# A change to a kernel

A Trainium2 kernel in Tile. Each change is traced through the code before it is run; then its result is given, and at the end why.

## The inputs

From the reference program:

~~~python
D_MODEL = 1024
BATCH = 1
SEQ = 512
DEPTH = 2
GRID_W = 64
CTX_LEN = 256
N_MIXERS = 3
CHUNK = 128
NORM_EPS = 1e-6
RET_HEADS = 4
RET_QK_DIM = 256
RET_V_DIM = 512
RET_QK_WIDTH = RET_HEADS * RET_QK_DIM
RET_WIDTH = RET_HEADS * RET_V_DIM
ROPE_BASE = 10000.0
GM_WIDTH = 2 * D_MODEL
GM_GROUPS = 8
RW_HEAD = 64
RW_WIDTH = D_MODEL
RW_HEADS = RW_WIDTH // RW_HEAD
RW_LORA = 64
RW_LNX_EPS = 64e-5
N_RET = len(range(0, DEPTH, N_MIXERS))
N_GM = len(range(1, DEPTH, N_MIXERS))
N_RW = len(range(2, DEPTH, N_MIXERS))
kernel_name = 'hybrid_retention_gmlp_rwkv7_prefix_dit'
F32 = jnp.float32
~~~

The reference program's inputs, by name, type and shape:

~~~text
x: float32 [1, 512, 1024]
c: float32 [1, 1024]
ctx: float32 [1, 256, 1024]
c_ctx: float32 [1024]
ada_w: float32 [2, 1024, 3072]
ada_b: float32 [2, 3072]
norm_g: float32 [2, 1024]
final_g: float32 [1024]
ret_w_in: float32 [1, 1024, 6144]
ret_decay: float32 [1, 2, 4]
ret_w_out: float32 [1, 2048, 1024]
gm_w_in: float32 [1, 1024, 6144]
gm_vnorm_g: float32 [1, 2048]
gm_w_s: float32 [1, 8, 128, 128]
gm_b_s: float32 [1, 8, 128]
gm_w_out: float32 [1, 2048, 1024]
rw_mu: float32 [0, 6, 1024]
rw_w_rkvg: float32 [0, 4, 1024, 1024]
rw_w0: float32 [0, 2, 1024]
rw_w1: float32 [0, 2, 1024, 64]
rw_w2: float32 [0, 2, 64, 1024]
rw_a0: float32 [0, 2, 1024]
rw_a1: float32 [0, 2, 1024, 64]
rw_a2: float32 [0, 2, 64, 1024]
rw_k_k: float32 [0, 1024]
rw_k_a: float32 [0, 1024]
rw_r_k: float32 [0, 16, 64]
rw_lnx_g: float32 [0, 1024]
rw_lnx_b: float32 [0, 1024]
rw_w_out: float32 [0, 1024, 1024]
~~~

## The kernel

This version passes the check below. Parts that the changes do not touch are left out, as marked.

~~~python
from contextlib import ExitStack
import concourse.bass as bass
import concourse.tile as tile
from concourse import mybir
from concourse._compat import with_exitstack
F32 = mybir.dt.float32
F32R = mybir.dt.float32r
AF = mybir.ActivationFunctionType
ALU = mybir.AluOpType
AX = mybir.AxisListType
P = 128
D = 1024
KT = D // P
SEQ = 512
CTX = 256
HEADS = 4
NT = SEQ // P
NC_T = CTX // P
NK = NT + NC_T
EPS = 1e-6
XW = SEQ + (NT - 1) * P
CW = SEQ + (NC_T - 1) * P
TW = XW + CW
HS = 256
N_WARM = 10
NOSYNC = mybir.DependencyInfo(mybir.DependencyClass.NoSync, mybir.DependencyReason.DATA)
def f32(ap):
    return ap.bitcast(F32)
class Queue:
    def __init__(self, tc, engine):
        self.tc, self.engine, self.kept, self.pinned = tc, engine, False, False
        self.last = self.recent = None
    def fence(self):
        self.last = self.recent
    def __getattr__(self, name):
        op = getattr(self.engine, name)
        def call(*args, **kw):
            made = op(*args, **kw)
            ins = getattr(made, "ins", made)
            before = self.recent if self.pinned else self.last
            if before is not None:
                self.tc.add_manual_dep(ins, before.name, NOSYNC, reason="order of the text")
            self.recent = ins
            if self.kept:
                self.last = ins
            return made
        return call
@with_exitstack
def hybrid_kernel(ctx, tc, xT_d, cT_d, cv_d, sv_d, rows_d, ada0_d, adag_d, w_d, rope_d, dec_d, ws_d, id_d, out_d):
    nc = tc.nc
    pe, act, dve, sp = (Queue(tc, e) for e in (nc.tensor, nc.scalar, nc.vector, nc.sync))
    sb = ctx.enter_context(tc.tile_pool(name="sb", bufs=1))
    ps = ctx.enter_context(tc.tile_pool(name="ps", bufs=8, space=bass.MemoryType.PSUM))
    dram = ctx.enter_context(tc.tile_pool(name="dram", bufs=1, space=bass.MemoryType.DRAM))
    def st(shape, tag, dt=F32, bufs=1, name=None):
        return sb.tile(shape, dt, tag=tag, name=name or tag, bufs=bufs)
    T2 = 11
    HL = 4
    def lay(sizes, bufs=1):
        for tag, n in sizes.items():
            st([P, n // 4], tag, name="lay", bufs=bufs)
    lay({"ones": 512, "sv": 448, "ident": 512, "eps": 4, "cpad": 1024, "root": 4, "lg": 32, "gs0": 64, "sh0": 64,
         "sq0": 16, "sq1": 16, "sq2": 16, "rs0": 1024, "rs1": 1024, "rs2": 1024, "shb": 16, "gate0": 32, "gs1": 32,
         "sh1": 32, "shs": 16, "la": 32, "lb": 32, "lc": 32, "sum0": 16, "sum1": 16, "bns": 768, "mv": 32, "rv": 16})
# ... lines 65 to 68 left out
    lay({"s0": 4096, "s2": 4096, "s3": 4096, "rope": 4096, "w6": 4096, "g2": 4096, "hl0": 8320})
    lay({"t2": 2048}, T2)
    lay({"hl1": 8320, "hl2": 8320, "hl3": 8320})
    lay({"w0": 4096, "w1": 4096, "w2": 4096, "w3": 4096, "w7": 4096, "g0": 4096, "g1": 4096, "dec": 4 * TW})
    hls = [0]
    def hl_tile(moves=False):
        i = hls[0] % HL
        hls[0] += 1
        t = st([P, 2080], f"hl{i}", F32R, name="hl")
        o = 32 if moves != (i % 2 == 1) else 0
        return t[:, o:o + 2048].rearrange("p (a n) -> p a n", a=2)
    def t2(name, shape=(P, 512), dt=F32):
        return st(list(shape), "t2", dt, bufs=T2, name=name)
    def pt(shape=(P, 512), tag="ps"):
        return ps.tile(list(shape), F32, tag=tag, name="pst", bufs=6 if tag == "ps" else 2)
    mm = pe.matmul
    def mm3(out, l, r, first, last):
        (lh, ll), (rh, rl) = l, r
        mm(out, ll, rh, start=first, stop=False, skip_group_check=True)
        mm(out, lh, rl, start=False, stop=False, skip_group_check=True)
        mm(out, lh, rh, start=False, stop=last, skip_group_check=True)
    def split(hl, src, late=None):
        h, l = hl
        act.copy(h, src)
        low = lambda: dve.tensor_tensor(l, src, f32(h), ALU.subtract)
        if late is None:
            low()
        else:
            late.append(low)
    def spill(dst, src):
        nc.gpsimd.dma_start(dst, src)
    def load(dst, src):
        sp.dma_start(dst, src)
    USES = {"B11": ("11",), "B12": ("12",), "T1": ("12", "11"), "T2": ("22", "11"), "B21": ("21",), "T3": ("22", "12"),
            "B22": ("22",), "T4": ("21", "11")}
    AT = {"B11": "11", "B12": "12", "T1": "11", "T2": "11", "B21": "21", "T3": "12", "B22": "22", "T4": "21"}
    WITH = {"B11": "A11", "B21": "A12", "T1": "S1", "T2": "S2", "B22": "S4", "T3": "S3", "T4": "A22"}
    PAIRED = ("B11", "B21", "T1", "T2", "B22", "T3", "T4")
    SINGLE = ("B11", "T1", "T2", "B21", "T3", "B22", "T4")
    class Stream:
        def __init__(self):
            self.items, self.loads, self.raws, self.left, self.tiles = [], [], {}, {}, {}
            self.free, self.stage, self.done, self.sent, self.at = [], 0, 0, 0, -1
            self.gate = self.limit = self.cap = None
            self.summed = set()
        def quad(self, q, names, place=None):
            for name in names:
                self.item(q, name, place)
        def item(self, q, name, place=None):
            self.items.append((q, name, USES[name], AT[name], place))
        def single(self, q, name="plain"):
            self.items.append((q, name, ("w",), "w", None))
        def load(self, key, slots, stage, parts):
            self.loads.append((key, slots, stage, parts))
        def pump_n(self, n):
            self.cap = self.sent + n
            self.pump()
        def pump(self):
            while self.sent < (self.cap or len(self.loads)):
# ... lines 128 to 132 left out
                r = st([P, 1024], ok[0], name="raw")
                for dst, src in parts:
                    load(dst(r), src)
                self.raws[key] = r
                self.left[key] = [ok[0], sum(it[0] == key[0] and key[1] in it[2] for it in self.items)]
# ... lines 138 to 154 left out
        def begin(self):
            q, name, uses, at, place = self.items[self.done]
            self.pump()
            r, hl = self.raws[q, at], hl_tile()
            self.tiles[self.done] = hl
            self.done += 1
            return hl, r, lambda: self.drop(q, uses)
        def sum(self, n):
            if n >= len(self.items) or n in self.summed:
                return
            q, name, uses, at, place = self.items[n]
            if name[0] not in ("T", "gated") or any((q, u) not in self.raws for u in uses):
                return
            self.summed.add(n)
            raw = lambda u: self.raws[q, u]
            r = raw(at)
            if name[0] == "gated":
                g = self.gate[:, name[1]:name[1] + 512].unsqueeze(1).to_broadcast([P, 2, 512])
                rr = r.rearrange("p (e n) -> p e n", e=2)
                dve.tensor_tensor(rr, rr, g, ALU.mult)
            else:
                dve.tensor_tensor(r, raw(uses[0]), raw(uses[1]), ALU.subtract)
        def drop(self, q, uses):
            for u in uses:
                e = self.left[q, u]
                e[1] -= 1
                if not e[1]:
                    self.free.append(e[0])
            self.pump()
        def get(self, ahead=2):
            self.at += 1
            self.upto(self.at + 1 + ahead)
            return self.tiles.pop(self.at)
    Q = Stream()
    W = [f"w{i}" for i in range(7)]
    Q.free += W + ["g0"]
    def narrow_parts(a, b, kh):
        return [(lambda r, s=s: r[:, s * 512:s * 512 + 512], w_d[t][:, kh * 512:kh * 512 + 512]) for s, t in enumerate((a, b))]
    def wide_parts(base, kh, nh):
        return [(lambda r, c=c: r[:, c * 512:c * 512 + 512].rearrange("p (k n) -> p k n", k=2),
                 w_d[base + 2 * kh + c].rearrange("p (k n) -> p k n", k=2)[:, :, nh * HS:nh * HS + HS]) for c in range(2)]
    def parts_of(q, u):
        kind, i = q[0], q[1]
        kh, nh = int(u[0]) - 1, int(u[1]) - 1
        if kind == "kq":
            b = 16 * i + (0 if nh else 2)
            return narrow_parts(b, b + 1, kh)
        if kind == "vz":
            return wide_parts(16 * i + (8 if nh else 4), kh, q[2])
        if kind == "v1":
            return wide_parts(64 + 4 * i, kh, nh)
        return narrow_parts(80 + 2 * i + nh, 96 + 2 * i + nh, kh)
    RAWS = ("11", "12", "22", "21")
    QUADS = (("kq", 0), ("vz", 0, 0), ("vz", 0, 1), ("vz", 1, 0), ("vz", 1, 1), ("kq", 1), ("vz", 2, 0), ("vz", 2, 1),
             ("kq", 2), ("vz", 3, 0), ("kq", 3), ("vz", 3, 1))
    PLAIN = ("B11", "B12", "B21", "B22")
# ... lines 211 to 224 left out
    PROJECTED = len(Q.items)
    def place_at(tag):
        return lambda: st([P, 2, 1024], tag, F32R, name="hl_e")
# ... lines 228 to 237 left out
    def add_out(p, js=range(4)):
        for j in js:
            q = ("o", 4 * p + j)
            h = j // 2 * 512
            Q.single(q, ("gated", h) if p == 3 else "plain")
            Q.load((q, "w"), W, 2, [(lambda r, e=e: r[:, 512 * e:512 * e + 512], w_d[112 + 4 * p + 2 * (j % 2) + e][:, h:h + 512])
                                    for e in range(2)])
    UZ = 8
# ... lines 246 to 253 left out
    A = {}
    def op(key):
        A[key] = st([P, 2, 4, HS], "o" + key, F32R)
    def keep(key, src, ks=(0, 4)):
        k = slice(*ks)
        split((A[key][:, 0, k, :], A[key][:, 1, k, :]), src[:, k, :])
    inside, inside_t = [], []
    def between_modes():
        pr = pt((P, P))
        mm(pr, ones, ones, start=True, stop=True)
    def features(bank, a, w, fresh, ks=range(4)):
        for kt in ks:
            if kt == 3 and inside:
                inside.pop(0)()
            r = (a[:, 0, kt, :], a[:, 1, kt, :])
            for s in range(2):
                o = s * 512 + kt * P
                mm3(bank[:, s * HS:s * HS + HS], (w[:, 0, o:o + P], w[:, 1, o:o + P]), r, fresh and kt == 0 and s == 0, kt == 3)
    def features_first(bank, a, w, fresh, kt):
        rh, rl = a[:, 0, kt, :], a[:, 1, kt, :]
        for m, r in ((0, rh), (1, rh), (0, rl)):
            for s in range(2):
                o = s * 512 + kt * P
                first = fresh and kt == 0 and (m, s) == (0, 0) and r is rh
                mm(bank[:, s * HS:s * HS + HS], w[:, m, o:o + P], r, start=first, stop=kt == 3, skip_group_check=True)
    def tokens(bank, a, w, fresh, ks=range(4)):
        for kt in ks:
            if kt == 1 and inside_t:
                inside_t.pop(0)()
            r = (w[:, 0, kt * HS:kt * HS + HS], w[:, 1, kt * HS:kt * HS + HS])
            for t in range(2):
                l = (a[:, 0, kt, t * P:t * P + P], a[:, 1, kt, t * P:t * P + P])
                mm3(bank[:, t * HS:t * HS + HS], l, r, fresh and kt == 0 and t == 0, kt == 3)
    class Product:
        def __init__(self, product, done, side=None, z="tm"):
            self.product, self.done, self.side, self.z_tag, self.s = product, done, side, z, {}
        def snap(self, key, bank):
            t = self.s[key] = t2("snap")
            act.copy(t, bank)
        def plus(self, key, bank, name):
            t = self.s.pop(key)
            dve.tensor_tensor(t, bank, t, ALU.add)
            self.done(name, t)
        def beside(self, name, w):
            if self.side is None:
                return
            if name == "B11":
                self.c = pt()
                self.product(self.c, self.side[:, :, 0:4, :], w, True)
            else:
                self.product(self.c, self.side[:, :, 4:8, :], w, False)
                self.done("c", self.c)
        def run(self, name, w):
            if name == "B11":
                self.x = pt()
            elif name == "B21":
                self.y = pt(tag="tm")
            elif name == "T1":
                self.z = pt(tag=self.z_tag)
            bank = getattr(self, {"B21": "y", "T1": "z", "B22": "z"}.get(name, "x"))
            self.product(bank, A[WITH[name]], w, name in ("B11", "B21", "T1"))
# ... lines 315 to 328 left out
            if name in ("B11", "B21"):
                self.beside(name, w)
    pe.kept = True
    ones = st([P, P], "ones")
    dve.memset(ones, 1.0)
    sv = st([P, 112], "sv")
    cv = st([P, KT, 2], "cv")
    ident = st([P, P], "ident")
    eps = st([P, 1], "eps")
    dve.memset(eps, EPS)
    xq = {(t, g): st([P, 4, HS], f"s{2 * t + g}", name="xq") for t in range(2) for g in range(2)}
    cq = [st([P, 4, HS], f"g{2 + g}", name="cq") for g in range(2)]
    def load_x(t):
        for g in range(2):
            load(xq[t, g], xT_d[:, 4 * g:4 * g + 4, t * HS:t * HS + HS])
    ada_w = {}
    ADA_AT = ("oS1", "oS2", "oS4", "oA22", "oS1", "oS2", "oS4", ("w7", "g1"))
    def ada0_load(kb):
        at = ADA_AT[kb]
        if type(at) is str:
            whole = st([P, 2, 1024], at, name="ada_w")
            ada_w[kb] = [whole[:, c] for c in range(2)]
        else:
            ada_w[kb] = [st([P, 1024], tag, name="ada_w") for tag in at]
        for c in range(2):
            load(ada_w[kb][c], ada0_d[2 * kb + c])
    nc.scalar.dma_start(cv, cv_d)
    nc.scalar.dma_start(ident, id_d)
    load_x(0)
    load(sv, sv_d)
# ... lines 359 to 364 left out
    for kb in (2, 3):
        ada0_load(kb)
    warm = pt()
    def fill(n):
        for i in range(n):
            mm(warm[:, :P], ones, ones, start=True, stop=True, skip_group_check=True)
    fill(N_WARM)
    adab0 = sv[:, 0:32].rearrange("p (s k r) -> p s k r", s=2, r=2)
# ... lines 373 to 379 left out
    dve.memset(cpad, 0.0)
    act.kept = dve.kept = True
    root = st([P, 1], "root")
    act.activation(root, eps, AF.Silu)
# ... lines 384 to 407 left out
    def half_rows(src, g, t):
        for i in range(2):
            pq = pt()
            for k in range(4):
                pe.transpose(pq[:, k * P:k * P + P], src[:, k, i * P:i * P + P], ident)
            if i == 0:
                act.activation(t2("junk0"), pq, AF.Square, scale=1.0 / 32.0, accum_out=sq[t][:, g, 0:1])
            else:
                dve.bn_stats(bnx[:, t, g, :], pq)
    def inverse(t, then=None):
        s, mv = sq[t], mvx[:, t, :]
        dve.bn_aggr(mv, bnx[:, t, :, :])
        dve.scalar_tensor_tensor(s[:, 1, 1:2], mv[:, 0:1], mv[:, 0:1], mv[:, 1:2], ALU.mult, ALU.add)
        dve.tensor_tensor(s[:, 1, 0:1], s[:, 0, 0:1], s[:, 1, 0:1], ALU.add)
        act.activation(s[:, 1, :], s[:, 1, :], AF.Sqrt, bias=eps, scale=1.0)
        if then:
            then()
        dve.reciprocal(s[:, 1, :], s[:, 1, :])
    def spread(t):
        pr = pt((P, HS), tag="tm")
        for i in range(2):
            mm(pr[:, i * P:i * P + P], sq[t][:, 1, i:i + 1].to_broadcast([P, P]), ident, start=True, stop=True)
        return pr
    def copied(pr, name):
        rs = st([P, HS], name)
        act.copy(rs, pr)
        return rs
    def ada0_mm(kb):
        pa = pt((P, HS), tag="tm")
        rows = ada_w.pop(kb)
        for k in range(KT):
            j = k % 4
            mm(pa[32 * j:32 * j + 32, :], cpad[:, k, :], rows[k // 4][:, j * HS:j * HS + HS], start=(k < 4), stop=(k >= 4))
        e = t2("adae", (P, HS))
        act.copy(e, pa)
        return e
    def ada0_cols(kb, e):
        pq = pt((P, HS), tag="tm")
        for b in range(2):
            pe.transpose(pq[:, b * P:b * P + P], e[:, b * P:b * P + P], ident)
        s = st([P, 2, 2], "ada_s", bufs=2)
        v = pq.rearrange("p (b g r) -> p b r g", b=2, g=4)
        dve.tensor_reduce(s, v[:, :, 0:2, :], axis=AX.X, op=ALU.add)
        dve.tensor_tensor(gs0[:, kb, :], s[:, 0, :], adab0[:, 1, kb, :], ALU.add)
        dve.tensor_tensor(sh0[:, kb, :], s[:, 1, :], adab0[:, 0, kb, :], ALU.add)
        dve.scalar_tensor_tensor(gs0[:, kb, :], gs0[:, kb, :], 1.0, g0[:, kb, :], ALU.add, ALU.mult)
    hc = st([P, 2, KT, HS], "hc", F32R)
    def shifted(f, b, h, l):
        act.activation(h, f, AF.Identity, bias=b, scale=1.0)
        dve.scalar_tensor_tensor(l, f, b, f32(h), ALU.add, ALU.subtract)
    rope = st([P, 2, SEQ], "rope")
    q_d = [[dram.tile([P, 512], F32, name=f"q{h}{t}", tag=f"q{h}{t}") for t in range(2)] for h in range(HEADS)]
    k_d = [[dram.tile([P, 512], F32, name=f"k{h}{t}", tag=f"k{h}{t}") for t in range(2)] for h in range(HEADS)]
    kc_d = [dram.tile([P, 512], F32, name=f"kc{h}", tag=f"kc{h}") for h in range(HEADS)]
    v_d = [[dram.tile([P, 2, 512], F32, name=f"v{h}{t}", tag=f"v{h}{t}") for t in range(2)] for h in range(HEADS)]
    vc_d = [dram.tile([P, 2, 512], F32, name=f"vc{h}", tag=f"vc{h}") for h in range(HEADS)]
    z_d = [[dram.tile([P, 2, 512], F32, name=f"z{h}{t}", tag=f"z{h}{t}") for t in range(2)] for h in range(HEADS)]
    def settled(c):
        t = t2("snap")
        act.copy(t, c)
        return t
    later = []
    def kq_done(h):
        def done(name, c):
            later.append(lambda: kq_finish(h, name, c))
        return done
    def kq_finish(h, name, c):
        if name == "c":
            spill(kc_d[h], c if h == 0 else settled(c))
            return
        th, dst = int(name[0]) - 1, (k_d, q_d)[int(name[1]) - 1]
        sl = slice(th * HS, th * HS + HS)
        two = lambda x: x.rearrange("p (m t) -> p m t", m=2)
        a, b = t2("rope_a"), t2("rope_b")
        for x, w in ((a, 0), (b, 1)):
            dve.tensor_tensor(two(x), two(c), rope[:, w, sl].unsqueeze(1).to_broadcast([P, 2, HS]), ALU.mult)
        dve.tensor_tensor(a[:, 0:HS], a[:, 0:HS], b[:, HS:], ALU.subtract)
        dve.tensor_tensor(a[:, HS:], a[:, HS:], b[:, 0:HS], ALU.add)
        spill(dst[h][th], a)
    def vz_done(h, fh):
        fs = slice(fh * HS, fh * HS + HS)
        def done(name, c):
            if name in ("11", "21", "c"):
                dst = vc_d[h] if name == "c" else v_d[h][int(name[0]) - 1]
                s = c if name == "11" else settled(c)
                spill(dst[:, :, fs], s.rearrange("p (t n) -> p t n", t=2))
                return
            act.activation(c, c, AF.Silu)
            spill(z_d[h][int(name[0]) - 1][:, :, fs], c.rearrange("p (t n) -> p t n", t=2))
        return done
    def project(q):
        if q[0] == "kq":
            return Product(features, kq_done(q[1]), hc)
        return Product(tokens, vz_done(q[1], q[2]), hc)
    f11, f12, f21, f22 = xq[0, 0], xq[0, 1], xq[1, 0], xq[1, 1]
    rs = {}
    NAMES = (("A11", "A12"), ("A21", "A22"))
    AT_S3 = {"A21": "oS3"}
    def come(*what, then=None):
        made = []
        for kb, th in what:
            g, k = divmod(kb, 4)
            r = th // 2
            if r:
                f, h, l = cq[g][:, k, :], hc[:, 0, kb, :], hc[:, 1, kb, :]
            else:
                name = NAMES[th][g]
                if k == 0:
                    A[name] = st([P, 2, 4, HS], AT_S3.get(name, "o" + name), F32R)
                f, h, l = xq[th, g][:, k, :], A[name][:, 0, k, :], A[name][:, 1, k, :]
            dve.scalar_tensor_tensor(f, f, gs0[:, kb, r:r + 1], rs[th], ALU.mult, ALU.mult)
            made.append((f, sh0[:, kb, r:r + 1], h, l))
        if then:
            then()
        for f, b, h, l in made:
            act.activation(h, f, AF.Identity, bias=b, scale=1.0)
        for f, b, h, l in made:
            dve.scalar_tensor_tensor(l, f, b, f32(h), ALU.add, ALU.subtract)
    w0, bank = {}, {}
    def plain(kb, th, nhs=range(2), product=None):
        g = kb // 4
        for nh in nhs:
            if th == 0 and kb % 4 == 0:
                w0[g, nh] = Q.get(ahead=0)
        if th == 2:
            if kb == 0:
                bank["c"] = pt()
            features(bank["c"], hc[:, :, 4 * g:4 * g + 4, :], w0[g, 0], g == 0, (kb % 4,))
            return
        for nh in nhs:
            if kb == 0:
                bank[th, nh] = pt()
            if product:
                product(bank[th, nh], A[NAMES[th][g]], w0[g, nh], g == 0, kb % 4)
            else:
                features(bank[th, nh], A[NAMES[th][g]], w0[g, nh], g == 0, (kb % 4,))
    def cut(tile, k0, k1):
        hl, r, done = tile
        at = lambda x: x.rearrange("p (s k n) -> p s k n", s=2, k=4)[:, :, k0:k1, :]
        h, l = at(hl[:, 0, :]), at(hl[:, 1, :])
        def low():
            dve.tensor_tensor(l, at(r), f32(h), ALU.subtract)
            if k1 == 4:
                done()
        act.copy(h, at(r))
        return low
    half_rows(xq[0, 0], 0, 0)
    fill(2)
    half_rows(xq[0, 1], 1, 0)
    inverse(0)
    es = ada0_mm(0)
    fill(4)
    half_rows(xq[1, 0], 0, 1)
    rs[0] = copied(spread(0), "rs0")
    ada0_cols(0, es)
    w11 = Q.begin()
    def rest_of_x():
        half_rows(xq[1, 1], 1, 1)
        cut(w11, 0, 1)()
    come((0, 0), then=rest_of_x)
    fill(6)
    inverse(1, cut(w11, 1, 2))
    plain(0, 0, (0,), features_first)
    w12 = Q.begin()
    cut(w12, 0, 1)()
    es = ada0_mm(1)
    rs[1] = pr = spread(1)
    come((0, 1), then=lambda: ada0_cols(1, es))
    rs[1] = copied(pr, "rs1")
    plain(0, 0, (1,))
    plain(0, 1, (0,), features_first)
    plain(0, 1, (1,), features_first)
    come((1, 0), (1, 1))
    for w, k0, k1 in ((w12, 1, 2), (w11, 2, 4)):
        cut(w, k0, k1)()
    ada0_load(4)
    Q.pump_n(2)
    for g in range(2):
        load(cq[g], cT_d[:, 4 * g:4 * g + 4, :])
    ada0_load(5)
    plain(1, 0, (0,), features_first)
    es = ada0_mm(2)
    ada0_load(6)
    ada0_load(7)
    load(rope, rope_d)
    plain(1, 1, (0,))
    ada0_cols(2, es)
    come((2, 0), (2, 1))
    cut(w12, 2, 4)()
    plain(1, 0, (1,))
    plain(1, 1, (1,))
    es = ada0_mm(3)
    shb = st([P, 4], "shb")
    plain_done = kq_done(0)
    held = {}
    def hold(*keys):
        for key in keys:
            i = len(held)
            if i % 2 == 0:
                two = st([P, 2, 512], f"g{1 + i // 2}", name="held")
            else:
                two = held[i - 1]
            held[i] = two
            act.copy(two[:, i % 2, :], bank[key])
            plain_done(key if key == "c" else f"{key[0] + 1}{key[1] + 1}", two[:, i % 2, :])
    CTX_COME = {4: (0, 1, 2), 5: (3, 4), 6: (5, 6, 7)}
    CTX_PLAIN = {5: (0, 1, 2), 6: (3, 4), 7: (5, 6, 7)}
    for kb in range(2, 8):
        if kb == 3:
            Q.upto(3)
        plain(kb, 0)
        if kb + 1 < 8:
            ada0_cols(kb + 1, es)
            come((kb + 1, 0), (kb + 1, 1))
        if kb == 3:
            half_rows(cq[0], 0, 2)
        if kb in (3, 7):
            Q.upto({3: 4, 7: 6}[kb])
        plain(kb, 1)
        if kb + 2 < 8:
            es = ada0_mm(kb + 2)
        if kb == 2:
            Q.cap = None
            Q.pump()
        if kb == 3:
            half_rows(cq[1], 1, 2)
            inverse(2)
        if kb == 4:
            rs[2] = copied(spread(2), "rs2")
        come(*((k, 2) for k in CTX_COME.get(kb, ())))
        if kb == 6:
            Q.upto(5)
        if kb == 7:
            hold((0, 0), (0, 1), (1, 0), (1, 1))
            op("S1")
            dve.tensor_tensor(f22, f21, f22, ALU.add)
            dve.tensor_tensor(shb, sh0[:, 0:4, 0], sh0[:, 4:8, 0], ALU.add)
            for k in range(4):
                shifted(f22[:, k, :], shb[:, k:k + 1], A["S1"][:, 0, k, :], A["S1"][:, 1, k, :])
        for k in CTX_PLAIN.get(kb, ()):
            plain(k, 2)
    hold("c")
    Q.limit = PROJECTED
    act.kept = dve.kept = False
    def sum_s2():
        op("S2")
        dve.tensor_tensor(f22, f22, f11, ALU.subtract)
        for k in range(4):
            shifted(f22[:, k, :], sh0[:, 4 + k, 0:1], A["S2"][:, 0, k, :], A["S2"][:, 1, k, :])
    def sum_s4():
        op("S4")
        dve.tensor_tensor(f12, f12, f22, ALU.subtract)
        keep("S4", f12)
    def sum_s3():
        op("S3")
        dve.tensor_tensor(f11, f11, f21, ALU.subtract)
        keep("S3", f11)
    spot = [0]
    def bg_raw(tags):
        spot[0] += 1
        return st([P, 1024], tags[spot[0] % len(tags)], name="bg")
    def ada_piece(i, tag, tags):
        a = st([P, D], tag, name="ada_a")
        rows = []
        for k in range(KT + 1):
            if k < KT:
                rows.append(bg_raw(tags))
                load(rows[k], adag_d[8 * i + k])
            if k == 0:
                yield None
                continue
            r, c = rows[k - 1], cpad[:, k - 1, 0:1]
            if k == 1:
                dve.tensor_scalar(a, r, c, None, ALU.mult)
            else:
                dve.scalar_tensor_tensor(a, r, c, a, ALU.mult, ALU.add)
            yield None
        yield a
    def columns(a, dst):
        pr = pt(tag="tm")
        for j in range(2):
            mm(pr[32 * j:32 * j + 32, :], ones[:, 0:32], a[:, j * 512:j * 512 + 512], start=True, stop=True)
        e = t2("cole")
        act.copy(e[0:64, :], pr[0:64, :])
        yield
        pq = pt((P, 4, 64), tag="tm")
        for b in range(4):
            pe.transpose(pq[:, b, :], e[0:64, b * P:b * P + P], ident[0:64, 0:64])
        v = pq.rearrange("p b (j r) -> p r j b", r=32)
        dve.tensor_copy(dst.rearrange("p (j b) -> p j b", j=2), v[:, 0, :, :])
    gate0 = st([P, KT], "gate0")
    gs1 = st([P, KT], "gs1")
    sh1 = st([P, KT], "sh1")
    shs = st([P, 4], "shs")
    def background():
        for i in range(4):
            a = None
            for a in ada_piece(i, *(("g1", ("g2", "g3")) if i < 3 else ("oA22", ("w2", "w3")))):
                if a is None:
                    yield
            yield
            if i == 0:
                yield from columns(a, gate0)
                dve.tensor_tensor(gate0, gate0, gateb0, ALU.add)
            elif i == 1:
                yield from columns(a, sh1)
                dve.tensor_tensor(sh1, sh1, adab1[:, 0, :], ALU.add)
                dve.tensor_tensor(shs, sh1[:, 0:4], sh1[:, 4:8], ALU.add)
            elif i == 2:
                yield from columns(a, gs1)
                dve.tensor_tensor(gs1, gs1, adab1[:, 1, :], ALU.add)
                dve.scalar_tensor_tensor(gs1, gs1, 1.0, g1, ALU.add, ALU.mult)
            else:
                gb = st([P, D], "g1", name="gateb1")
                load(gb, rows_d[0:1, :].partition_broadcast(P))
                yield
                yield
                yield
                for j in range(2):
                    pr = pt(tag="tm")
                    mm(pr, ones, a[:, j * 512:j * 512 + 512], start=True, stop=True)
                    dve.tensor_tensor(gb[:, j * 512:j * 512 + 512], pr, gb[:, j * 512:j * 512 + 512], ALU.add)
                Q.gate = gb
            yield i
    bg = background()
    def aside(work):
        act.pinned = dve.pinned = True
        r = next(work, None)
        act.pinned = dve.pinned = False
        return r
    def step():
        return aside(bg)
    dts = {}
    def decay(h, tags=("w1", "g0")):
        dt = dts[h] = st([P, TW], "dec", name="dt")
        es = []
        for i in range(3):
            for j in range(len(es), min(i + 2, 3)):
                es.append(bg_raw(tags))
                load(es[j], dec_d[2 * j])
            e = es[i]
            act.activation(e[:, 0:512], e[:, 0:512], AF.Exp, scale=lg[:, h:h + 1])
            act.activation(e[:, 512:], e[:, 512:], AF.Exp, scale=lg[:, 4 + h:5 + h])
            n = min(512, max(0, XW - 512 * i))
            o = 512 * i
            if n:
                dve.tensor_tensor(dt[:, o:o + n], e[:, 0:n], e[:, 512:512 + n], ALU.mult)
            if n < 512:
                dve.tensor_tensor(dt[:, o + n:o + 512], e[:, n:512], e[:, 512 + n:], ALU.add)
            if i == 0:
                z = P * (NT - 1)
                dve.tensor_tensor(dt[:, z:z + P], dt[:, z:z + P], ident, ALU.add)
            yield
    qk = {}
    def halves(t):
        h, l = t[:, 0], t[:, 1]
        act.copy(h, f32(l))
        dve.tensor_tensor(l, f32(l), f32(h), ALU.subtract)
    def load_qk(h):
        tags = ("s0", "s1", "s2", "s3", "w4") if h % 2 == 0 else ("rope", "w5", "w6", "g2", "g3")
        srcs = (k_d[h][0], q_d[h][0], k_d[h][1], kc_d[h], q_d[h][1])
        t = []
        for tag, src in zip(tags, srcs):
            t.append(st([P, 2, 2, HS], tag, F32R, name="qk"))
            load(f32(t[-1][:, 1]).rearrange("p a b -> p (a b)"), src)
            if len(t) % 2:
                yield
        for x in t:
            halves(x)
            yield
        qk[h] = (t[1], t[4]), (t[0], t[2]), t[3]
        yield
    wos = {}
    def load_wo(h):
        raws = []
        for c in range(4):
            for j in range(len(raws), min(c + 2, 4)):
                raws.append(st([P, 1024], ("w0", "w7")[j % 2], name="raw"))
                load(raws[j], w_d[16 * h + 12 + j])
            if c == 0:
                yield
            w = hl_tile()
            split((w[:, 0, :], w[:, 1, :]), raws[c])
            wos.setdefault(h, []).append(w)
            yield
    vv = {}
    def load_v(h):
        v = []
        for tag, src in zip(("oA11", "oS1", "oS2"), (*v_d[h], vc_d[h])):
            v.append(st([P, 2, 2, 512], tag, F32R, name="v"))
            load(f32(v[-1][:, 1]), src)
            yield
        z = st([P, NT, 512], "oA12", name="z")
        for t in range(2):
            load(z[:, 2 * t:2 * t + 2, :], z_d[h][t])
        yield
        for x in v:
            halves(x)
            yield
        vv[h] = v, z
        yield
    def popped():
        if later:
            later.pop(0)()
    def drained(gen):
        for _ in gen:
            pass
    two = {q: project(q) for q in pair}
    sums = {("B11", 1): sum_s2, ("T1", 0): sum_s4, ("T2", 0): sum_s3, ("B22", 0): decay_logs}
    inside_t.append(between_modes)
    for name in PAIRED:
        for i, q in enumerate(pair):
            two[q].run(name, Q.get())
            sums.get((name, i), lambda: None)()
        if name not in ("B11", "T1"):
            popped()
    Q.free.remove("g0")
    dec0 = decay(0, ("g0", "s3"))
    pieces = []
    qk0 = load_qk(0)
    v0 = load_v(0)
    for n, q in enumerate(QUADS[3:]):
        pr = project(q)
        if n == 0:
            inside_t.append(between_modes)
        for i, name in enumerate(SINGLE):
            pr.run(name, Q.get())
            if i % 2:
                popped()
            if 2 not in pieces and i not in (2, 4):
                pieces.append(step())
            if n == 5 and i % 2 == 0:
                aside(dec0)
            if n >= 6:
                aside(qk0)
            if n == 8:
                aside(v0)
    while later:
        popped()
    drained(dec0)
    drained(qk0)
    drained(v0)
    acc = st([P, KT, SEQ], "hc", name="acc")
    def attend(h, qs, vs):
        q, k, kc = qk.pop(h)
        v, z = vv.pop(h)
        dt = dts[h]
        og = [st([P, 2, 4, HS], tag, F32R, name="og") for tag in ("oS3", "oS4")]
        steps = [(hf, j) for hf in range(2) for j in range(0, NK, 2)]
        ph, po, pend, due = {}, {}, [], []
        def key(j):
            return (k[j // 2], j % 2) if j < NT else (kc, j - NT)
        def score(hf, j):
            p = pt(tag="tm")
            for o in range(2):
                src, jj = key(j + 1 - o)
                for m in range(2):
                    l = (src[:, 0, m, jj * P:jj * P + P], src[:, 1, m, jj * P:jj * P + P])
                    mm3(p[:, o * HS:o * HS + HS], l, (q[hf][:, 0, m, :], q[hf][:, 1, m, :]), m == 0, m == 1)
            j1 = j + 1
            s0 = hf * HS - P * j1 + P * (NT - 1) if j < NT else XW + hf * HS - P * (j1 - NT) + P * (NC_T - 1)
            base = dt[:, s0:s0 + HS]
            both = bass.AP(base.tensor, base.offset, [base.ap[0], (P, 2), (1, HS)])
            two = lambda x: x.rearrange("p (o t) -> p o t", o=2)
            a = t2("pf")
            dve.scalar_tensor_tensor(two(a), two(p), 1.0 / 16.0, both, ALU.mult, ALU.mult)
            if due:
                dve.fence()
            hl = t2("ph", dt=F32R), t2("pl", dt=F32R)
            split(hl, a)
            ph[hf, j] = hl
        def pv(hf, j):
            if j == 0:
                po[hf] = [pt(), pt()]
            h, l = ph.pop((hf, j))
            src = v[j // 2]
            for jj in range(2):
                for t in range(2):
                    o = (1 - jj) * HS + t * P
                    mm3(po[hf][t], (h[:, o:o + P], l[:, o:o + P]), (src[:, 0, jj, :], src[:, 1, jj, :]),
                        j + jj == 0, j + jj == NK - 1)
            if j == NK - 2:
                finish(hf)
        def finish(hf):
            ss = st([P, 2], "ss", bufs=2)
            for t in range(2):
                act.activation(t2("junk"), po[hf][t], AF.Square, accum_out=ss[:, t:t + 1])
            act.activation(ss, ss, AF.Sqrt, bias=eps, scale=1.0 / 512)
            due.append(lambda: gated(hf, ss))
            if hf == 1:
                due.pop(0)()
        def gated(hf, ss):
            dve.reciprocal(ss, ss)
            gts = []
            for t in range(2):
                g = t2("gt")
                dve.scalar_tensor_tensor(g, po[hf][t], ss[:, t:t + 1], z[:, 2 * hf + t, :], ALU.mult, ALU.mult)
                gts.append(g)
            pend.append((hf, gts))
        def flip():
            hf, gts = pend.pop(0)
            for fp in range(2):
                pq = pt()
                for b in range(2):
                    for t in range(2):
                        o = b * HS + t * P
                        pe.transpose(pq[:, o:o + P], gts[t][:, (2 * fp + b) * P:(2 * fp + b) * P + P], ident)
                src = pq.rearrange("p (b t) -> p b t", b=2)
                split((og[hf][:, 0, 2 * fp:2 * fp + 2, :], og[hf][:, 1, 2 * fp:2 * fp + 2, :]), src)
        LAG = 2
        wo = load_wo(h)
        for i in range(len(steps) + LAG):
            if i < len(steps):
                score(*steps[i])
            if due:
                due.pop(0)()
                aside(qs)
                aside(wo)
            if i >= LAG:
                pv(*steps[i - LAG])
            if due:
# ... lines 929 to 934 left out
            if (h, i) == (0, 2):
                sp.pinned = True
                for c in range(4):
                    load(acc[:, 2 * c:2 * c + 2, :], xT_d[:, 2 * c:2 * c + 2, :])
# ... lines 939 to 944 left out
    def project_out(ws, og, flip, parts, then=None, between=None, prepare=None):
        for hf in range(2):
            sl = slice(hf * HS, hf * HS + HS)
            for c in range(4):
# ... lines 949 to 957 left out
                for mi in range(2):
                    m = 2 * c + mi
                    if between and mi == (hf == 1 and c < 2):
                        between(hf, c)
                    p = pt((P, HS))
                    for kk in range(4):
                        o = kk * 256 + mi * P
# ... lines 965 to 978 left out
    vt_d = [dram.tile([P, NT, HS], F32, name=f"vt{i}", tag=f"vt{i}") for i in range(8)]
    x1_d = [dram.tile([P, 512], F32, name=f"x1{i}", tag=f"x1{i}") for i in range(8)]
    flipped = []
    sums = [st([P, 2, 2], f"sum{hf}", name="sums") for hf in range(2)]
    quarter = {q: st([P, 4, HS], f"s{i}", name="f" + q) for i, q in enumerate(("11", "12", "21", "22"))}
    def half_sum(hf, m):
        if hf == 1:
            sl = slice(hf * HS, hf * HS + HS)
            v = quarter["22"][:, m % 4, :]
            if m < 4:
                act.activation(v, acc[:, m, sl], AF.Copy, scale=gs1[:, m:m + 1])
            else:
                dve.scalar_tensor_tensor(v, acc[:, m, sl], gs1[:, m:m + 1], v, ALU.mult, ALU.add)
    def by_tokens(hf, g):
        for i in range(2):
            t = 2 * hf + i
            pq = pt()
            for k in range(4):
                pe.transpose(pq[:, k * P:k * P + P], acc[:, 4 * g + k, t * P:t * P + P], ident)
            act.activation(t2("junk0"), pq, AF.Square, accum_out=sums[hf][:, g, i:i + 1])
            flipped.append((2 * t + g, pq))
    def residual():
        while flipped:
            i, pq = flipped.pop(0)
            xs = t2("xs")
            act.copy(xs, pq)
            spill(x1_d[i], xs)
    def inverse(hf):
        s = sums[hf]
        dve.tensor_scalar(s[:, 0, :], s[:, 0, :], 1.0 / D, EPS, ALU.mult, ALU.add)
        for i in range(2):
            act.activation(s[:, 1, i:i + 1], s[:, 1, i:i + 1], AF.Sqrt, bias=s[:, 0, i:i + 1], scale=1.0 / D)
        dve.reciprocal(s[:, 1, :], s[:, 1, :])
    def rms(hf):
        pr = pt((P, HS), tag="tm")
        for i in range(2):
            mm(pr[:, i * P:i * P + P], sums[hf][:, 1, i:i + 1].to_broadcast([P, P]), ident, start=True, stop=True)
        rs = st([P, HS], "rs1", name="rs1")
        act.copy(rs, pr)
        act.fence()
        return rs.unsqueeze(1).to_broadcast([P, 4, HS])
    def scaled(f, hf, g, rb):
        dve.tensor_tensor(f, acc[:, 4 * g:4 * g + 4, hf * HS:hf * HS + HS], rb, ALU.mult)
        for k in range(4):
            kk = 4 * g + k
            act.activation(f[:, k, :], f[:, k, :], AF.Identity, bias=sh1[:, kk:kk + 1], scale=gs1[:, kk:kk + 1])
# ... lines 1025 to 1074 left out
    def prepare():
        Q.stage = 2
        Q.free += V1_SLOTS[len(W):] + [w for w in W if w not in Q.free]
        Q.pump()
        Q.upto(FIRST_V1 + 4)
    def turned(hf, c):
        first_half(hf, c)
        if hf == 1 and c >= 2:
            Q.upto(FIRST_V1 + 3 + c)
    project_out(wos.pop(HEADS - 1), og, flip, (), then=half_sum, between=turned, prepare=prepare)
    bns = st([P, NT, 8, 6], "bns")
    def v1_done(cb):
        def done(name, c):
            if name == "21":
                t = t2("snap")
                act.copy(t, c)
                c = t
            th, nh = int(name[0]) - 1, int(name[1]) - 1
            stats.append((th, 2 * cb + nh, c))
            spill(vt_d[2 * cb + nh][:, 2 * th:2 * th + 2, :], c.rearrange("p (t n) -> p t n", t=2))
        return done
    stats = []
    def statistics(n):
        while len(stats) > n:
            th, cb, c = stats.pop(0)
            for t in range(2):
                dve.bn_stats(bns[:, 2 * th + t, cb, :], c[:, t * HS:t * HS + HS])
# ... lines 1102 to 1139 left out
    def yf(f):
        return ys[f % 6] if f < 14 else late_y[f - 14]
    def out1(p, hfs=range(2)):
        for hf in hfs:
            ws = [Q.get() for _ in range(2)]
            settle()
            for t in range(NT):
                last = (p, hf, t) == (3, 1, NT - 1)
                for c in range(2 if last else 1):
                    n = HS if last else 512
                    pr = pt((P, n))
                    for k in range(4):
                        y = yf(4 * p + k)
                        w = ws[k // 2][:, :, k % 2 * 512 + c * n:k % 2 * 512 + c * n + n]
                        mm3(pr, (y[:, 0, t * P:t * P + P], y[:, 1, t * P:t * P + P]), (w[:, 0, :], w[:, 1, :]), k == 0, k == 3)
                    if last:
                        last_part(t, c, pr)
                    else:
                        drain(p, t, hf, pr)
    def drain(p, t, hf, pr):
        h = slice(hf * 512, hf * 512 + 512)
        s = o1[t][:, h]
        if p == 0:
            act.copy(s, pr)
            return
        dve.tensor_tensor(s, pr, s, ALU.add)
        if p == 2:
            dve.tensor_tensor(s, s, Q.gate[:, h], ALU.mult)
            nc.gpsimd.dma_start(s, x1_d[2 * t + hf], accum_op=ALU.add)
        if p == 3:
            final(t, hf, s, h)
    ends = {}
    def final(t, hf, s, h):
        if hf == 0:
            ends[t] = (st([P, 2], "fss", bufs=4), st([P, D], f"w{t}", name="o"))
        ss, o = ends[t]
        act.activation(t2("junk1"), s, AF.Square, accum_out=ss[:, hf:hf + 1])
        if hf == 0:
            dve.tensor_scalar(ss[:, 0:1], ss[:, 0:1], 1.0 / D, EPS, ALU.mult, ALU.add)
# ... lines 1179 to 1187 left out
        load(rows[:, 512:], o[:, 512:])
    def last_part(t, c, pr):
        ss, o = ends[t]
        h = slice(512 + c * HS, 512 + c * HS + HS)
        s = o1[t][:, h]
        dve.tensor_tensor(s, pr, s, ALU.add)
        act.activation(t2("junk1")[:, 0:HS], s, AF.Square, accum_out=ss[:, 1:2])
        if c == 0:
            dve.scalar_tensor_tensor(ss[:, 0:1], ss[:, 1:2], 1.0 / D, ss[:, 0:1], ALU.mult, ALU.add)
# ... lines 1197 to 1208 left out
    def load_vt(i):
        v = vts[i] = st([P, NT, HS], "w7", name="vt")
        load(v, vt_d[i])
    def norm_vt(i):
        for n in range(NT):
            v = vts[i][:, n, :]
            act.activation(v, v, AF.Identity, bias=nm[:, n:n + 1], scale=rv[:, n:n + 1])
    def gate_f(f, pm, mine):
        g = f // 2
        a = t2("ya")
        z1 = t2("yz")
        bb = bsb[:, g * P:g * P + P].unsqueeze(1).to_broadcast([P, NT, P])
        for th in range(2):
            act.activation(z1[:, th * HS:th * HS + HS], mine[th][:, HS:], AF.Silu)
# ... lines 1223 to 1232 left out
    def settle():
        while behind:
            behind.pop(0)()
    def spatial(i, s, pms):
        pm = pms[s] = pt()
        for n in range(NT):
            mm(pm[:, n * P:n * P + P], vts[i][:, n, s * P:s * P + P], wsT[:, i * P:i * P + P], start=True, stop=True)
    for i in range(UZ):
        got, pms = {}, {}
# ... lines 1242 to 1270 left out
    def tiles(w):
        return np.ascontiguousarray(w)
# ... lines 1273 to 1277 left out
    two = lambda v: np.repeat(col(v), 2, axis=1)
# ... lines 1279 to 1295 left out
    def cols(w, n):
        k, m = w.shape
        return w.reshape(k // P, P, m // n, n).transpose(2, 1, 0, 3)
    def narrow(w):
        return cols(w, P).reshape(-1, P, 1024)
    def wide(w):
        t = w.reshape(4, 2, P, 512).transpose(0, 2, 1, 3)
        return t.reshape(4, P, 1024)
# ... lines 1304 to 1320 left out
def _constants():
# ... lines 1322 to 1332 left out
    e2 = np.concatenate([np.maximum(-d, 0), SEQ - sc + p], axis=1)
    m1 = np.concatenate([d >= 0, np.ones((P, CW), bool)], axis=1)
    m2 = np.concatenate([d <= 0, np.ones((P, CW), bool)], axis=1)
    dec = np.zeros((2 * (TW // 512), P, 1024), f)
    for i in range(TW // 512):
# ... lines 1338 to 1341 left out
_ORDER = ["xT", "cT", "cv", "sv", "rows", "ada0", "adag", "w", "rope", "dec", "ws", "id"]
def kernel(**inputs):
# ... lines 1344 to 1352 left out
    for name in _ORDER:
        a = laid[name]
        arrays[f"in_{name}_dram"] = a
        args.append(nc.dram_tensor(f"in_{name}_dram", a.shape, _mybir.dt.from_np(a.dtype), kind="ExternalInput").ap())
    out = nc.dram_tensor("out_0_dram", (SEQ, D), _mybir.dt.float32, kind="ExternalOutput").ap()
# ... lines 1358 to 1362 left out
~~~

## The check

Each version is built for the chip and then run in the instruction-level simulator with its race detector on. The run must end, and the outputs must be finite and agree with the reference within bounds. A version can fail by a data race, a semaphore race, a deadlock, NaN or inf, wrong values, a read of memory that it has not written, or a refusal by the build. The simulator fills memory that was never written with NaN and refuses most reads of bytes that still belong to an earlier tile. Tile gives a tile its slot at its first write; tiles of one tag take their slots in the order in which the code first writes them, while other ready work may be reordered; a deadlock over slots is found when the kernel is built.

## Change 1, to the kernel above

~~~diff
--- before.py
+++ after.py
@@ -683,18 +683,21 @@
                 dve.scalar_tensor_tensor(a, r, c, a, ALU.mult, ALU.add)
             yield None
         yield a
+    def summed(a):
+        pr = pt((P, HS), tag="tm")
+        for j in range(4):
+            mm(pr[32 * j:32 * j + 32, :], ones[:, 0:32], a[:, j * HS:j * HS + HS], start=True, stop=True)
+        e = t2("cole", (P, HS))
+        act.copy(e, pr)
+        return e
     def columns(a, dst):
-        pr = pt(tag="tm")
-        for j in range(2):
-            mm(pr[32 * j:32 * j + 32, :], ones[:, 0:32], a[:, j * 512:j * 512 + 512], start=True, stop=True)
-        e = t2("cole")
-        act.copy(e[0:64, :], pr[0:64, :])
+        e = summed(a)
         yield
-        pq = pt((P, 4, 64), tag="tm")
-        for b in range(4):
-            pe.transpose(pq[:, b, :], e[0:64, b * P:b * P + P], ident[0:64, 0:64])
+        pq = pt((P, 2, P), tag="tm")
+        for b in range(2):
+            pe.transpose(pq[:, b, :], e[:, b * P:b * P + P], ident)
         v = pq.rearrange("p b (j r) -> p r j b", r=32)
-        dve.tensor_copy(dst.rearrange("p (j b) -> p j b", j=2), v[:, 0, :, :])
+        dve.tensor_copy(dst.rearrange("p (j b) -> p j b", j=4), v[:, 0, :, :])
     gate0 = st([P, KT], "gate0")
     gs1 = st([P, KT], "gs1")
     sh1 = st([P, KT], "sh1")
@@ -722,10 +725,13 @@
                 load(gb, rows_d[0:1, :].partition_broadcast(P))
                 yield
                 yield
+                e = summed(a)
                 yield
                 for j in range(2):
                     pr = pt(tag="tm")
-                    mm(pr, ones, a[:, j * 512:j * 512 + 512], start=True, stop=True)
+                    for i in range(2):
+                        r = 64 * j + 32 * i
+                        mm(pr[:, i * HS:i * HS + HS], ones[r:r + 1, :], e[r:r + 1, :], start=i == 0, stop=True, skip_group_check=True)
                     dve.tensor_tensor(gb[:, j * 512:j * 512 + 512], pr, gb[:, j * 512:j * 512 + 512], ALU.add)
                 Q.gate = gb
             yield i
~~~

### Trace

1. The diff, hunk by hunk.
- Hunk 1a adds `summed(a)`: PSUM tile `pr` [128, 256], tag "tm" (bufs 2); four matmuls into partitions 32j..32j+31; SBUF tile `e` "cole" [128, 256], tag "t2"; one `act.copy`.
- Hunk 1b rewrites `columns`: it calls `summed`; `pq` goes from (128, 4, 64) to (128, 2, 128); two full transposes replace four of 64 partitions; the `dst` view goes from j=2 to j=4.
- Hunk 2a adds `e = summed(a)` before the third `yield` of the `i == 3` branch of `background`: one more "tm" tile, one more "t2" tile held over a yield.
- Hunk 2b replaces one K=128, N=512 matmul per `j` with two K=1, N=256 matmuls from partition `r = 64 * j + 32 * i`, both into the same `pr` [128, 512].

2. `summed`, by hand. `a` is [128, 1024], written in `ada_piece` by `dve.tensor_scalar(a, r, c, None, ALU.mult)` and then accumulated. j=0 reads columns 0:256 into partitions 0:32; j=2 reads 512:768 into 64:96; j=3 reads 768:1024 into 96:128. `ones[:, 0:32]` is K=128, M=32, row tile 0 each time; the column tile is 0, 32, 64, 96. Does one `start=True` spoil another? The zero region is the bank times the written quadrants, and each j owns one quadrant with one matmul, so nothing accumulates across them. Writes from different column tiles into one bank, on disjoint partitions, are allowed at the same time. Partition 96 is among the legal tile positions 0/32/64/96. All 128 partitions by 256 columns are written before `act.copy(e, pr)` reads them, so `e` has no unwritten bytes. Result: e[32j + r, c] is the column sum of feature 256j + c, for every r.

3. Transposes in `columns`. b=0 reads e[:, 0:128] and writes pq[:, 0, :], bytes 0..511 of the bank; b=1 reads e[:, 128:256] and writes bytes 512..1023. Both use the whole array with the 128×128 `ident`, loaded by `nc.scalar.dma_start(ident, id_d)`. pq[p, b, q] = e[q, 128b + p]; with q = 32j + r this is feature 256j + 128b + p = (2j + b)·128 + p. The second transpose clears bits, not data, and nothing adds onto the first. The view "p b (j r) -> p r j b" at r=0 has shape [128, 4, 2]; `dst` is [128, 8] viewed as [128, 4, 2], column k = 2j + b. So dst[p, k] holds feature 128k + p. Old form: feature 512j + 128b + p, column 4j + b, again 128k + p. Samples: k=0 is (0,0), k=5 is (2,1) giving 640 + p, k=7 is (3,1) giving 896 + p. `gate0`, `sh1` and `gs1` keep their values.

4. Values in hunk 2b. j=0, i=0: r=0, e[0, :] is features 0:256, broadcast by `ones[0:1, :]` (K=1, M=128) to pr[:, 0:256]. j=0, i=1: r=32, features 256:512 to pr[:, 256:512]. j=1: r=64 and r=96, features 512:768 and 768:1024. These match `gb[:, j * 512:j * 512 + 512]`. Flags: `start=i == 0` clears the written-bits of the whole bank on all four quadrants, since M=128; the i=1 matmul finds columns 256:512 clear and overwrites. Taken in order, the arithmetic equals the old sum.

5. Operand legality in hunk 2b. `ones[r:r + 1, :]` and `e[r:r + 1, :]` start on the same partition, one of 0, 32, 64, 96, which fixes the row tile; the output starts at partition 0. Both inputs are fp32 in SBUF, the output is fp32 in PSUM, 256 columns, inside one bank. Each matmul alone is legal by those rules.

6. Neighbours on TensorE in hunk 2b. Do the two matmuls of one `j` collide? `pr = pt(tag="tm")` is 512 fp32 = 2048 bytes a partition, exactly one bank. i=0 runs in row tile 0 (or 64), i=1 in row tile 32 (or 96). Both write partitions 0..127, so they share all four quadrants of that bank; only the columns differ. The Trainium skill, "PSUM — Partial Sum Buffer", states that different row tiles may not access one bank at the same time, that software has to synchronise them, and that two such writes into one bank × quadrant raised the collision error when measured at four or more fp32 columns; here there are 256. It also warns that a different address in the same bank × quadrant still collides.

7. What stands between the two? In the loop `for i in range(2):` nothing is issued between them. `pe.kept = True` makes `Queue.call` add `self.tc.add_manual_dep(ins, before.name, NOSYNC, ...)`, an edge of class NoSync: it fixes issue order and adds no semaphore. The Trainium skill, "TensorE: Matmul & The Clock Gate", states that matmuls start and end in program order, but also that matmuls in different row groups run concurrently, starting about 4 ns apart; 256 columns stream for over 100 ns. Tile gives two TensorE instructions on one bank queue order only, which suffices except across row tiles. The second matmul needs `ones`, `e` and the slot of `pr`, all already awaited by the first, so it has no wait of its own. `skip_group_check=True` concerns the accumulation group and adds no ordering. The pair at r=0 and r=32 therefore writes one bank unsynchronised, on every schedule, and r=64 with r=96 repeats it.

8. Across `j`: the two `pr` tiles are separate "tm" tiles. If both are live they sit in different banks; if the second reuses the first's slot, it waits for the release after `dve.tensor_tensor(gb[...], pr, ...)`. Either way r=32 and r=64 are kept apart. The `pr` of `summed` is released by `act.copy(e, pr)` before the matmuls that read `e` can start.

9. Slots. In `columns` the order of "tm" and "t2" allocations is unchanged and the tiles are smaller, so tag sizes stay at 2048 bytes. In the `i == 3` branch `summed` adds a "tm" tile whose release needs only the `act.copy` and a free "t2" slot out of 11; `e` stays live over one `yield`. `a` (tag "oA22") is now released one step earlier, after the four matmuls of `summed`. The `step()` calls that drive this branch are not printed, so a slot cycle there cannot be followed from the code; the printed call stops once `2` is in `pieces`.

10. Removed lines. The old `mm(pr, ones, a[...], start=True, stop=True)` waited on the VectorE writes of `a`; that wait moves to `summed`. It was one full-array matmul per bank, which is why the old code had no pair of row tiles in one bank. The old 64-partition transposes all used row tile 0.

11. Weighing. Shapes, indices, flags and first writes close in steps 2 to 5. The fault of steps 6 and 7 is certain on every schedule: two K=1 matmuls from row tiles 0 and 32 write the same PSUM bank and quadrants with queue order only. A slot deadlock from step 9 is only possible and has no support in the printed lines. A refusal at build time for the same pair, or for the row tile at 96, is the second candidate, but no printed line shows such a check. The forecast is that the build passes and the race detector reports a PSUM bank conflict at j=0, i=1 of the `i == 3` branch.

Verdict before the run: it fails with a data race (chance of passing: 17 in 100).

### Result

The version failed with a data race.

~~~text
PsumBankConflict: PSUM bank conflict (core 0): PE WRITE(pst_5567) and the earlier PE WRITE(pst_5567) both use PSUM bank 6, partitions 0-31, and nothing orders them: the earlier instruction is PE instruction #3623 and engine PE is only synchronized with PE instructions through #3586. PSUM collision: two Tensor Engine matmuls from different row tiles (stationary operands at SBUF partitions 0 and 32, tiling mode 32x128) write the same PSUM bank quadrant (partitions 0-127 and 0-127) without ordering. The PE array runs different row tiles of one tiling mode concurrently; on trn2 this is NRT error 1004 (PSUM_COLLISION) at 4 or more fp32 columns per matmul and silently wrong sums at 1-2 columns.
Prior Instruction I-5568 :  PE Matmult wait:S[DVE_49]>=528 out=[dt.float32@pst_5567_set:[[512, 128], [1, 256]]] in=[dt.float32@cole_5481_set:[[256, 1], [1, 256]], dt.float32@ones_126_set:[[128, 1], [1, 128]]] start_tensor_calc=True stop_tensor_calc=True tile_size=(32, 128) tile_position=(0, 0) 
Current Instruction I-5569 :  PE Matmult out=[dt.float32@pst_5567_set+256:[[512, 128], [1, 256]]] in=[dt.float32@cole_5481_set+8192:[[256, 1], [1, 256]], dt.float32@ones_126_set+4096:[[128, 1], [1, 128]]] start_tensor_calc=False stop_tensor_calc=True tile_size=(32, 128) tile_position=(32, 0)  update:S[PE_49]+=2
~~~

## Trying a fix

Steps 6 and 7 found this: the message's instructions I-5568 and I-5569 are i=0 and i=1 at j=0, row tiles 0 and 32, both in `pst_5567`, bank 6. Each row tile needs its own PSUM tile; r=64 with r=96 repeats the slip and is mended too.

~~~diff
--- before.py
+++ after.py
@@ -728,10 +728,9 @@
                 e = summed(a)
                 yield
-                for j in range(2):
-                    pr = pt(tag="tm")
-                    for i in range(2):
-                        r = 64 * j + 32 * i
-                        mm(pr[:, i * HS:i * HS + HS], ones[r:r + 1, :], e[r:r + 1, :], start=i == 0, stop=True, skip_group_check=True)
-                    dve.tensor_tensor(gb[:, j * 512:j * 512 + 512], pr, gb[:, j * 512:j * 512 + 512], ALU.add)
+                for j in range(4):
+                    pr = pt((P, HS), tag="tm")
+                    r = 32 * j
+                    mm(pr, ones[r:r + 1, :], e[r:r + 1, :], start=True, stop=True)
+                    dve.tensor_tensor(gb[:, j * HS:j * HS + HS], pr, gb[:, j * HS:j * HS + HS], ALU.add)
                 Q.gate = gb
             yield i
~~~

Each bank now receives one matmul before VectorE reads it, and a third or fourth tile waits for an earlier tile's release, so no two row tiles share a bank unordered. Columns 256j to 256j+255 still take row 32j. The branch takes four "tm" tiles instead of two, over two slots; each frees after its own add, so a slot cycle is unlikely. Row tile 96 and later code remain untested. Chance of passing: 86 in 100.

The patched version passed the check.

The pass confirms that one "tm" tile per row tile removes the conflict on all four rows, and that row tile 96 and the four-tile loop run through in the simulator; the patched version was not run on a chip. The count of four "tm" tiles instead of two holds for the loop alone: with the tile of `summed`, the branch takes five instead of three. It cures the fault. It gives up the shared bank of each pair: four adds of 256 columns replace two of 512, and over two slots the third and fourth matmuls wait for earlier adds.

## Why change 1 failed

The deciding rule is in the message and in the Trainium skill, "PSUM — Partial Sum Buffer": different row tiles of one tiling mode run concurrently and may not write one bank quadrant unordered, even on disjoint columns. Before the change, `mm(pr, ones, a[...])` was one full-array matmul per bank, so no pair of row tiles arose. The failing version would also go wrong on a chip: 256 columns is above the stated 4, where both sources give error 1004.

The trace in hindsight. Steps 6 and 7 decided it. One remark is false and changes nothing: step 9 calls the tiles of `columns` smaller, but `pq` holds 256 columns before (4·64) and after (2·128); only `pr` and `e` shrink. The runs settle both doubts of step 11: the build accepted the pair and the row tile at 96, and it found no slot deadlock. Step 9 left that question open because the remaining `step()` calls are left out; the patched version keeps `e = summed(a)` and passes with two more "tm" tiles. The repeat at r=64 and r=96 was not reported in the failing run; the patched version removes it too.

To carry over. When a change slices matmul operands at different start partitions (0, 32, 64, 96), check whether any two matmuls from different row tiles write the same PSUM bank and quadrant with no synchronisation between them. TensorE queue order does not separate different row tiles of one tiling mode, even on disjoint columns.
